# A change to a kernel

A Trainium2 kernel in raw Bass. Each change is traced through the code before it is run; then its result is given, and at the end why.

## The inputs

From the reference program:

~~~python
D_MODEL = 1024
BATCH = 1
SEQ = 512
DEPTH = 1
N_MIXERS = 2
EXPAND = 2
BRANCH = EXPAND * D_MODEL
EPS = 1e-6
DA_HEAD = 64
DA_HEADS = BRANCH // (2 * DA_HEAD)
DA_VDIM = 2 * DA_HEAD
Q_BLOCK = 128
S5_GROUP = 16
S5_GROUPS = BRANCH // S5_GROUP
S5_STATE = 64
S5_CHUNK = 128
DT_MIN = 1e-3
DT_MAX = 1e-1
POOL_WINDOWS = (2, 4, 8, 16)
POOL_GROUPS = len(POOL_WINDOWS)
POOL_GROUP_DIM = D_MODEL // 8
POOL_WIDTH = POOL_GROUPS * POOL_GROUP_DIM
DN_HEAD_DIM = 128
DN_HEADS = D_MODEL // 128
DN_WIDTH = DN_HEADS * DN_HEAD_DIM
CONV_WIDTH = 4
CHUNK = 64
FFN_HIDDEN = ((8 * D_MODEL // 3) + 127) // 128 * 128
N_SUBLAYERS = 3
RMS_EPS = 1e-6
L2_EPS = 1e-6
MIX_IN_SIZES = (POOL_WIDTH, DN_WIDTH, DN_WIDTH, DN_WIDTH, DN_WIDTH, DN_HEADS, DN_HEADS, D_MODEL, D_MODEL)
MIX_IN_WIDTH = int(sum(MIX_IN_SIZES))
MIX_IN_SPLITS = tuple(int(s) for s in np.cumsum(MIX_IN_SIZES)[:-1])
_drawn_inputs = setup_inputs
def setup_inputs(seed=0):
    out = dict(first_inputs(seed))
    for name, value in second_inputs(seed + 1).items():
        if name != "x":
            out[name + "_2"] = value
    return out
def setup_inputs(seed=0):
    import zlib
    import numpy as np
    out = dict(_drawn_inputs(seed))
    spreads = {}
    factors = {'l0_norm_g': 3.021,
     'l0_q_norm_g': 5.514,
     'l0_k_norm_g': 7.018,
     'l0_lam_q1': 200.0,
     'l0_lam_k2': 3.317,
     'l0_head_norm_g': 5.757,
     'ada_b_2': 7.054,
     'norm_g_2': 3.883,
     'a_log_2': 3.242,
     'dn_norm_g_2': 23.126,
     'pool_scale_2': 12.499}
    for name, (base, spread) in spreads.items():
        noise = np.random.default_rng([zlib.crc32(name.encode()), seed]).standard_normal(out[name].shape)
        drawn = base * np.exp(spread * noise) if base else spread * noise
        out[name] = __import__('jax').numpy.asarray(drawn.astype(out[name].dtype))
    for name, factor in factors.items():
        out[name] = (out[name] * factor).astype(out[name].dtype)
    return out
~~~

## The kernel

This version passes the check below. Parts that the changes do not touch are left out, as marked.

~~~python
from contextlib import ExitStack
import numpy as np
import concourse.bass as bass
from concourse import mybir
F32 = mybir.dt.float32
F32R = mybir.dt.float32r
ACT = mybir.ActivationFunctionType
ALU = mybir.AluOpType
T = 512
D = 1024
HEADS = 16
DNH = 8
FFN = 2816
LAM0 = 0.8 - 0.6
SLOT = 1024
NRAW = 4
NSPL = 3
# ... lines 18 to 22 left out
    at = 0
# ... lines 24 to 31 left out
NCONST = _place(CONST, [
    ("one1024", 128), ("one", 128), ("eps", 1), ("ident", 128), ("dist", 512), ("tri", 128), ("mneg", 128),
# ... lines 34 to 36 left out
def shape_constants():
    c = np.zeros((128, NCONST), np.float32)
    def put(name, a):
        at, n = CONST[name]
        c[:, at:at + n] = a
# ... lines 42 to 44 left out
    put("dist", np.where(dist >= 0, -dist, -BIG).astype(np.float32))
    f = np.arange(128)[None, :]
    put("ident", (p == f))
    put("tri", (p <= f))
    put("mneg", np.where(p <= f, 0.0, -BIG))
    put("bd64", (p // 64 == f // 64) / 64.0)
    put("one1024", 1.0 / 1024)
    put("one128", 1.0 / 128)
    put("one", 1.0)
    for g, w in enumerate((2, 4, 8, 16)):
        at = CONST["prec"][0] + 16 * g
        c[:, at:at + 16] = 1.0 / np.minimum(np.arange(1, 17), w)
    put("eps", 1e-6)
# ... lines 58 to 68 left out
class Tile:
    def __init__(self, kind, src, bank, rhs, freed, **more):
        self.kind, self.src, self.bank, self.rhs, self.freed, self.more = kind, src, bank, rhs, freed, more
        self.name, self.row, self.nk, self.col, self.cols = src
        self.slots = []
        self.done = 0
class Waits:
    def __init__(self, e):
        self.e, self.seen = e, {}
    def wait_ge(self, sem, value):
        if self.seen.get(id(sem), 0) < value:
            self.e.wait_ge(sem, value)
            self.seen[id(sem)] = value
def src(name, col, nk=8, row=0, cols=128):
    return (name, row, nk, col, cols)
# ... lines 84 to 90 stand in the diff
    def __init__(self):
        self.steps, self.slots, self.count, self.moves = [], [], {}, {}
        self.h_lasts = {}
        self.lagged = []
        self.attention()
        self.end_lag()
        self.out0()
        self.ffn(0, "ffn1_w_in_2", "ffn1_w_out_2")
        self.mixer()
        self.ffn(2, "ffn2_w_in_2", "ffn2_w_out_2")
        self.out_norm()
    def end_lag(self):
        for _, j in self.lagged:
            self.add("split", j=j)
        self.lagged = None
    def sig(self, name):
        self.count[name] = self.count.get(name, 0) + 1
        return self.count[name]
    def now(self, name):
        return (name, self.count.get(name, 0))
    def add(self, what, **d):
        self.steps.append((what, d))
        return d
# ... lines 114 to 119 left out
    def mm(self, t, k):
        if k % 8 == 0 and len(t.slots) == k // 8:
            self.slot(t, k)
        self.add("mm", t=t, k=k)
        if k == t.nk - 1:
            t.done = t.slots[-1] + 1
            self.add("out_" + t.kind, t=t, done=t.done, **t.more)
        if k % 8 == 7 or k == t.nk - 1:
            if self.lagged is None:
                self.add("split", j=t.slots[k // 8] + NSPL)
            else:
                self.lagged.append([SPLIT_LAG[t.slots[0] % 3], t.slots[k // 8] + NSPL])
        if self.lagged:
            if self.lagged[0][0] == 0:
                self.add("split", j=self.lagged.pop(0)[1])
            else:
                self.lagged[0][0] -= 1
    def steps_of(self, t):
        for k in range(t.nk):
            self.mm(t, k)
# ... lines 140 to 144 left out
    def fed(self, i):
        stage = i >= FED_FIRST
        later = i + FED_BUFS[stage]
        self.add("fed", i=i, next=later if later < (FED_FIRST, NFED)[stage] else None, fed=self.sig("fed"))
# ... lines 149 to 154 left out
    def raw(self, n, c):
        self.add("raw", n=n, c=c, rh=self.sig("rh"), rl=self.sig("rl"))
# ... lines 157 to 161 left out
    def raw_start(self, n, t0, t1, t2=None):
        tiles = [t for t in (t0, t1, t2) if t is not None]
        self.slot(t0, 0)
        self.slot(t1, 0)
        for k in range(8):
            if k == 2:
                self.last_square()
                self.raw(n, 7)
            if k == 6:
                self.shift_sum(n, len(tiles))
            if k < 7:
                self.add("mm", t=t0, k=k)
            if k == 6:
                self.add("mm", t=t0, k=7)
            self.add("mm", t=t1, k=k, raw=self.sig("rm") if k < 7 else None)
        if t2 is not None:
            self.slot(t2, 0)
            for k in range(8):
                self.add("mm", t=t2, k=k)
# ... lines 181 to 187 stand in the diff
        self.add("norm_c", n=n, c0=first, c1=8, rs=rs, raw=t1)
        self.add("split", j=t1.slots[0] + NSPL)
        for name in ("nv", "nh", "nl"):
            self.count[name] = self.count.get(name, 0) + 8
        self.raw_outs = [lambda i=i, t=t: self.add("out_" + t.kind, t=t, done=t.done, raw=i, rs=rs, last=tiles[-1].done,
                                                   shb=self.shb, **t.more) for i, t in enumerate(tiles)]
        if n == 2:
            return
        for i, out in enumerate(self.raw_outs):
            if i == 2:
                self.add("split", j=t2.slots[0] + NSPL)
# ... lines 199 to 208 stand in the diff
        elif c == 0:
            free = ("sqa", self.count.get("sqa", 0) + 1)
        else:
            free = ("sqa", self.sig("sqa"))
            d["sqa"] = free[1]
# ... lines 214 to 227 stand in the diff
        tiles = [tq, tk, tv, tq1]
# ... lines 229 to 250 stand in the diff
        mm(tq1, *range(8))
# ... lines 252 to 267 stand in the diff
        sig, add = self.sig, self.add
# ... lines 269 to 275 stand in the diff
        def tile(kind, col, bank=None, **d):
            return Tile(kind, src("l0_w_in", col), pb.take()[1] if bank is None else bank, "h", None, n=0, **d)
        def qk(h, w):
            m = n_qk[0]
            n_qk[0] += 1
            d = dict(m=m, free=qk_free[m % 4], sum_free=sq_free[m % 2], qe=sig("qe"), sq=sig("sq"), sqh=sig("sqh"))
            d["lo_free"] = 0
            if w:
                st[h]["q"]["after"] = d
            st[h]["qk"[w]] = d
            t = tile("qk", 2048 * w + 128 * h, d=d)
            t.freed = ("qe", d["qe"])
            return t
# ... lines 289 to 294 left out
        def vturn(h):
            add("vturn", h=h, bank=mi.take()[1], ve=st[h]["v"]["ve"], vt=sig("vt"), vn=sig("vn"))
# ... lines 297 to 303 left out
        def rstd(h, ho):
            todo = []
            def item(what, hh, sq):
                i = items[0] % 4
                items[0] += 1
                d = dict(what=what, h=hh, sq=sq, bank=mi.take()[1], r=i, free=rs_free[i], sum=sig("sum"), ln=sig("ln"),
                         rx=sig("rx"), rn=sig("rn"))
                rs_free[i] = ("rn", d["rn"])
                todo.append(d)
                return d
            if h is not None:
                for what in "qk":
# ... lines 316 to 319 left out
                    qk_free[a["m"] % 4] = ("rn", d["rn"])
# ... lines 321 to 331 left out
            add("scores", h=h, banks=banks, blocks=blocks, rn=st[h]["rn"], sc=[sig("sc"), sig("sc")], am=blocks[-1]["am"])
        def weigh(h, qb):
            add("weigh", h=h, qb=qb, z=4 * h + qb, ex=8 * h + 2 * qb + 2, w=sig("w"))
        def turnw(h, kb):
            wc = ("wca", sig("wca")) if kb < 3 else ("wcd", sig("wcd"))
            add("turnw", h=h, kb=kb, bank=mi.take()[1], wt=sig("wt"), wc=wc)
        def pv(h):
            st[h]["o"] = add("pv", h=h, bank=mi.take()[1], pv=sig("pv"), oc=sig("oc"), sq=sig("sq"), sqh=sig("sqh"),
                             free=st[h - 1]["osum"] if h else 0)
        def z_early(h):
            m = n_qk[0]
            n_qk[0] += 1
            d = dict(m=m, h=h, free=qk_free[m % 4], zs=sig("zs"), ze=sig("ze"), on=self.on[h])
            qk_free[m % 4] = ("ze", d["ze"])
# ... lines 346 to 351 stand in the diff
            def put(step, fn, *a):
                small.setdefault(step, []).append((fn, a))
            p, dd, o3 = i - 1, i - 2, i - 3
            if 0 <= p < HEADS:
                put(SCHED["rstd"], rstd, p, None)
            if 0 < i < HEADS:
                put(SCHED["lo"][0], sq_lo, i, "q")
            if i < HEADS:
                if i:
                    put(SCHED["lo"][1], sq_lo, i, "k")
            if o3 >= 0:
# ... lines 363 to 369 stand in the diff
                put(SCHED["v"], vturn, p)
                put(SCHED["table"], lambda h: add("table", h=h), p)
                for step, qbs in SCHED["c" if p else "c0"]:
                    put(step, scores, p, qbs)
                for qb in range(4):
                    put(SCHED["w" if p else "w0"][qb], weigh, p, qb)
            if 0 <= dd < HEADS:
                for kb in range(4):
                    put(SCHED["d"][kb], turnw, dd, kb)
                put(SCHED["pv"], pv, dd)
            step = 0
            def run(step):
                for fn, a in small.get(step, []):
                    fn(*a)
            tiles = []
            if i < HEADS:
                tiles = [lambda: qk(i, 0), lambda: qk(i, 1), lambda: v(i)]
                if i == 0:
                    first = [qk(0, 0), qk(0, 1), v(0), qk(1, 0)]
                    for t in first:
                        t.rhs = "r"
                    start = self.first_tiles(*first)
                    sq_lo(0, next(start))
                    sq_lo(0, next(start))
                    next(start)
                    tiles = []
                elif i == 1:
                    while step < 8:
                        run(step)
                        step += 1
# ... lines 400 to 406 stand in the diff
                for _ in self.steps_of(make()):
                    run(step)
                    step += 1
            while step < 24:
                run(step)
                step += 1
        self.pb01 = pb
    def out0(self):
        sig, add = self.sig, self.add
        add("fold0", rn=self.count["rn"])
        z_free = [("gl", 0)] * 4
        zr = Ring(range(4))
        for h in range(6, HEADS):
            i, _ = zr.take()
            d = dict(h=h, i=i, free=z_free[i], zs=sig("zs"), zm=sig("zm"), gh=sig("gh"), gl=sig("gl"), on=self.on[h])
# ... lines 422 to 429 left out
        def square(c):
            i, _ = zr.take()
            z_free[i] = self.square(1, c, v=("zb", i), free=z_free[i], acc_free=("gl", self.count["gl"]))
        first = len(self.slots) + 16
        at = {(6, 9): lambda: self.shift_row(1, 0, first), (7, 1): lambda: self.shift_row(1, 1, first + 1),
              (7, 8): lambda: self.shift_row(1, 2, first + 2), (5, 1): lambda: add("mod")}
        for step, c0, c1 in [(84, 0, 2), (90, 2, 4), (95, 4, 5), (101, 5, 6), (117, 6, 7)]:
            at[step // 16, step % 16] = lambda c0=c0, c1=c1: [self.raw(1, c) for c in range(c0, c1)]
        for c in range(8):
            r = sig("xr")
            t = Tile("res0", src("l0_w_out", 128 * c, 16), self.pb01.take()[1], "g", ("xr", r), c=c, xr=r)
            for k in self.steps_of(t):
                if k == 5 and c > 0:
                    square(c - 1)
                if (c, k) in at:
                    at[c, k]()
        self.last_square = lambda: square(7)
    def ffn(self, sub, w_in, w_out):
        sig, add = self.sig, self.add
# ... lines 449 to 464 left out
        if sub == 0:
            add("fed_start", stage=1, done=self.h_lasts[1] + 16, i=FED_FIRST, n=FED_BUFS[1])
# ... lines 467 to 472 left out
        ring, s_free = Ring(range(2)), [("rs", 0)] * 2
        def square(c):
            i, _ = ring.take()
            s_free[i] = self.square(n + 1, c, v=("sq", f, i), free=s_free[i], acc_free=("nl", 8 * n + 8))
        first = len(self.slots) + 24
        for c in range(8):
            r = sig("xr")
            t = Tile("res", src(w_out, 128 * c, 22), pb.take()[1], "a", ("xr", r), c=c, xr=r, sub=sub, f=f, back=None)
            for k in self.steps_of(t):
                if k == 5 and c > 0:
                    square(c - 1)
                    if n == 1:
                        self.raw(2, c - 1)
                if n == 1 and c == 7 and k in (2, 9):
                    self.shift_row(2, k // 9, first + k // 9)
        self.last_square = lambda: square(7)
        if n == 3:
            square(7)
    def mixer(self):
        sig, add = self.sig, self.add
# ... lines 493 to 511 left out
        for t, k in [(ba, k) for k in range(4)] + [(second, k) for k in range(4)] + [(t, k) for k in range(4, 8) for t in (ba, second)]:
            add("mm", t=t, k=k)
        def out(t):
            t.done = t.slots[-1] + 1
            add("out_" + t.kind, t=t, done=t.done, **t.more)
        def split(t):
            add("split", j=t.slots[0] + NSPL)
# ... lines 519 to 521 left out
        split(ba)
        self.raw_outs[1]()
        add("baturn", bank=turn)
        split(second)
# ... lines 526 to 530 left out
        for k in range(8):
            add("mm", t=last, k=k)
# ... lines 533 to 536 left out
        split(last)
# ... lines 538 to 561 left out
        def gd(c, ring):
            i, _ = zr.take()
            d = dict(c=c, i=i, free=z_free[i], gds=sig("gds"))
# ... lines 565 to 720 left out
        B = clock[0]
# ... lines 722 to 741 left out
        def square(c):
            i, _ = zr.take()
            s_free[i] = self.square(3, c, v=("zb3", i), free=s_free[i], acc_free=("hn", 8))
        first = len(self.slots) + 8
        def behind(c):
            square(c)
            self.raw(3, c)
            if 2 <= c < 5:
                self.shift_row(3, c - 2, first + c - 2)
# ... lines 751 to 754 left out
        self.last_square = lambda: square(7)
def model_kernel(nc: bass.Bass, wst, wfd, small_d, const_d, x_d, xd, modd, out_d):
    plan = Plan()
    slots, steps = plan.slots, plan.steps
    with ExitStack() as ctx:
# ... lines 760 to 781 left out
        ps = [ctx.enter_context(nc.psum_tensor(f"ps{i}", [128, 512], F32)) for i in range(8)]
        def C(name, a=0, b=None):
            at, n = CONST[name]
            return cst[:, at + a:at + (n if b is None else b)]
# ... lines 786 to 809 left out
        A = Arena(P1a, "a1", 16640)
        qk_raw, sqr = A.several(4), A.several(2)
        Vn, qn, kn = A.several(2), A.several(2), A.several(2)
# ... lines 813 to 819 left out
        B = Arena(P1b, "b1", 3072)
        zb, row1, acc1 = B.several(4), B(384), B()
        P1b.close()
        P1.close()
        ff = []
        for f in range(2):
            F = ExitStack()
            G = Arena(F, f"gffn{f}", (22 - 6 * (f == 0)) * 1024, F32R)
            if f == 0:
                with ExitStack() as early:
                    E = Arena(early, "fed", 6 * 1024)
                    late_row, late_buf = E(1024), E.several(FED_BUFS[1], 1024)
# ... lines 832 to 835 left out
            A = Arena(F, f"affn{f}", 4992)
            ff.append(dict(aH=aH, aL=aL, sq=A.several(2), rs=A(), tmp=A.several(2), sg=A.several(2),
# ... lines 838 to 844 left out
        A = Arena(M, "a3", 17664)
# ... lines 846 to 851 left out
        Kdr, rB, vB, gpb = [W[:, 0:512], W[:, 512:1024]], yab[0:2], yab[2:4], C("dist")
        Mc = ExitStack()
        A = Arena(Mc, "c3", 2056)
        cr, pool_buf = A.several(2, 516), A.several(2)
        Mc.close()
        A = Arena(M, "s3", 2048)
# ... lines 858 to 864 left out
        B = Arena(Mb, "b3", 8192)
        tq = B.several(12)
# ... lines 867 to 869 left out
        A = Arena(ctx, "af", 4608)
# ... lines 871 to 873 left out
        def fed_views(i):
            if i < FED_FIRST:
                at = 1024 + 1024 * (i % FED_BUFS[0])
                return xT[:, at:at + 1024], xT[:, 0:1024]
            return late_buf[i % FED_BUFS[1]], late_row
        s = {name: ctx.enter_context(nc.semaphore("s_" + name)) for name in plan.count}
        for name in ("small", "const", "first", "lam", "hi", "lo", "slot", "th", "rowd", "xb0", "xb1", "csb", "mod", "modd", "saved", "bd", "ba",
                     "bp", "crz", "outs", "dv", "ac", "dn2", "ob", "dso", "dsi", "slv", "dsb", "sba"):
            assert name not in s, name
            s[name] = ctx.enter_context(nc.semaphore("s_" + name))
        s_x = [ctx.enter_context(nc.semaphore(f"s_x{c}")) for c in range(8)]
        s_raw = [ctx.enter_context(nc.semaphore(f"s_raw{i}")) for i in range(NRAW)]
        s_ada = [ctx.enter_context(nc.semaphore(f"s_ada{i}")) for i in range(4)]
        s_pool = [ctx.enter_context(nc.semaphore(f"s_pool{i}")) for i in range(2)]
        def split_views(j):
            raw, at, n = (j % NRAW) * SLOT, (j % NSPL) * SLOT, slots[j][2] * slots[j][4]
            return wr[:, raw:raw + n], wH[:, at:at + n], wL[:, at:at + n]
        def square_view(d):
# ... lines 892 to 898 stand in the diff
            if n == 2:
                return AT[3], Xb[2:4]
            f = ff[n // 2] if n < 4 else None
            return (f["rs"], f["tmp"]) if f else (rs_f, None)
        def raw_views(n):
            if n == 2:
                return rhs["h"]
            if n == 0:
                return r0H, r0L
            a = ff[0]["aH"][0:16] if n == 1 else ff[1]["aH"][16:22] + ff[1]["aL"][0:10]
            return a[0:8], a[8:16]
        def shift_rows(n, i):
            return {1: row1, 2: ff[0]["row"], 3: tq[1]}[n][:, 128 * i:128 * i + 128]
# ... lines 912 to 941 left out
        def _(e):
            w = Waits(e)
            e.dma_start(sml[:], small_d).then_inc(s["small"], 16)
            e.dma_start(cst[:, 0:NFIRST], const_d[:, 0:NFIRST]).then_inc(s["first"], 16)
# ... lines 946 to 956 left out
            def move(what, d):
# ... lines 958 to 964 left out
                elif what == "saved":
                    w.wait_ge(s["nl"], 24)
# ... lines 967 to 986 left out
        def _(e):
            w = Waits(e)
            bank_free = [None] * 8
            def take(b):
                if bank_free[b] is not None:
                    name, value = bank_free[b]
                    w.wait_ge(s[name], value)
                return ps[b]
            def ready(t, k):
                if t.rhs == "r":
                    w.wait_ge(s["rl"], 8 * t.more["n"] + k + 1)
                elif t.rhs == "h":
                    w.wait_ge(s["nl"], 8 * t.more["n"] + k + 1)
                elif t.rhs == "g":
                    w.wait_ge(s["gl"], g_order.index(k) + 1)
                elif t.rhs == "a":
                    w.wait_ge(s["al"], 22 * t.more["f"] + k + 1)
# ... lines 1004 to 1007 left out
            def products(t, k, raw=None):
                j = t.slots[k // 8]
                if k == 0:
                    take(t.bank)
                    bank_free[t.bank] = t.freed
# ... lines 1013 to 1015 left out
                if t.rhs == "r":
                    xh, xl = raw_views(t.more["n"])
                else:
                    xh, xl = (ff[t.more["f"]]["aH"], ff[t.more["f"]]["aL"]) if t.rhs == "a" else rhs[t.rhs]
# ... lines 1020 to 1027 left out
                elif raw is not None:
                    i.then_inc(s["rm"], 1)
            for what, d in steps:
                if what == "mm":
                    products(d["t"], d["k"], d.get("raw"))
                elif what == "shift_sum":
                    b = take(6)
                    bank_free[6] = ("wb", d["wb"])
                    w.wait_ge(s["wb"], d["rows"])
                    for j in range(d["count"]):
                        i = e.matmul(b[:, 2 * j:2 * j + 2], shift_rows(d["n"], j), C("one", 0, 2), start=True, stop=True)
                    i.then_inc(s["modt"], 1)
                elif what == "start":
                    w.wait_ge(s["first"], 16)
                    w.wait_ge(s["lam"], 1)
# ... lines 1043 to 1054 stand in the diff
                        e.matmul(ps[7][:], C("one1024"), square_sum(d["n"]), start=True, stop=False).then_inc(s["stat"], 1)
                        w.wait_ge(s["nsq"], d["nsq"])
                        e.matmul(ps[7][:], C("one1024"), square_view(d), start=False, stop=True).then_inc(s["stat"], 1)
                elif what == "vturn":
                    b = take(d["bank"])
                    bank_free[d["bank"]] = ("vn", d["vn"])
                    w.wait_ge(s["const"], 16)
                    w.wait_ge(s["ve"], d["ve"])
                    for t in range(4):
                        i = e.transpose(b4(b, t), b4(vT0, t), C("ident"))
                    i.then_inc(s["vt"], 1)
                elif what == "rstd":
                    for d in d["items"]:
                        b = take(d["bank"])
                        bank_free[d["bank"]] = ("ln", d["ln"])
# ... lines 1070 to 1075 left out
                elif what == "scores":
                    h = d["h"]
                    for m in range(2):
                        take(d["banks"][m])
                        bank_free[d["banks"][m]] = ("am", d["am"][m])
# ... lines 1081 to 1089 left out
                elif what == "turnw":
                    h, kb = d["h"], d["kb"]
                    b = take(d["bank"])
                    bank_free[d["bank"]] = d["wc"]
                    for qb in range(kb, 4):
                        a = sum(128 * (j + 1) for j in range(qb)) + 128 * kb
                        w.wait_ge(s["w"], 4 * h + qb + 1)
                        i = e.transpose(b4(b, qb - kb), Wr[h % 2][:, a:a + 128], C("ident"))
                    i.then_inc(s["wt"], 1)
                elif what == "pv":
                    h = d["h"]
                    b = take(d["bank"])
                    bank_free[d["bank"]] = ("oc", d["oc"])
                    w.wait_ge(s["vn"], h + 1)
                    for kb in range(4):
# ... lines 1105 to 1108 left out
                        i = e.matmul(b[:, 512 - n:512], b4(Vn[h % 2], kb), WT[:, at:at + n], start=kb == 0, stop=kb == 3)
                    i.then_inc(s["pv"], 1)
                elif what == "pool_mid":
                    g = d["g"]
                    b = take(d["bank"])
                    bank_free[d["bank"]] = ("ya", d["ya"])
# ... lines 1115 to 1117 left out
                elif what == "ba_turn":
                    b = take(d["bank"])
                    bank_free[d["bank"]] = ("bd", 2)
                    w.wait_ge(s["bd"], 1)
                    for t in range(4):
                        i = e.transpose(b[:, 16 * t:16 * t + 16], b4(W, t)[0:16, :], C("ident")[0:16, 0:16])
                    i.then_inc(s["bp"], 1)
                elif what == "decays":
                    b = take(d["bank"])
                    bank_free[d["bank"]] = ("bd", 5)
                    w.wait_ge(s["bd"], 4)
                    e.matmul(b[:, 0:32], C("tri"), gg, start=True, stop=True)
                    e.matmul(b[:, 32:64], C("one"), gg, start=True, stop=True).then_inc(s["bp"], 1)
                elif what == "pool_out":
                    c, k = d["c"], d["k"]
                    if k == 0:
                        take(d["bank"])
                        bank_free[d["bank"]] = ("m1", d["m1"])
# ... lines 1136 to 1140 left out
                elif what == "l2_sum":
                    b = take(d["bank"])
                    bank_free[d["bank"]] = ("l2l", d["l2m"])
                    w.wait_ge(s["csq"], d["csq"])
                    e.matmul(b[:], C("one"), Xb[d["h"] % 4], start=True, stop=True).then_inc(s["l2m"], 1)
                elif what == "v_turn":
                    b = take(d["bank"])
                    bank_free[d["bank"]] = ("dvn", d["dvn"])
                    w.wait_ge(s["csi"], d["csi"])
                    for t in range(4):
                        i = e.transpose(b4(b, t), b4(VnD[d["h"]], t), C("ident"))
                    i.then_inc(s["dvt"], 1)
                elif what == "prep_x":
                    b, h = take(d["bank"]), d["h"]
                    bank_free[d["bank"]] = ("px1", d["px1"])
                    w.wait_ge(s["bd"], 4)
                    for t in range(4):
                        col = gg[:, 8 * t + h:8 * t + h + 1]
                        i = e.matmul(b4(b, t), col.broadcast_to([128, 128]), C("tri"), start=True, stop=True)
                    i.then_inc(s["pr1"], 1)
                elif what == "prep_k":
                    b, h = take(d["bank"]), d["h"]
                    bank_free[d["bank"]] = ("pa1", d["pa1"])
# ... lines 1164 to 1167 left out
                elif what == "prep_q":
                    b, h = take(d["bank"]), d["h"]
                    bank_free[d["bank"]] = ("pqo", d["pqo"])
# ... lines 1171 to 1174 left out
                elif what == "inv_t":
                    w.wait_ge(s["sba"], 64)
                    for hh in range(4):
                        b = take(d["banks"][hh])
                        bank_free[d["banks"][hh]] = ("ix", d["ix"][hh])
                        for t in range(4):
                            i = e.transpose(b4(b, t), b4(AT[4 * d["g"] + hh], t), C("ident"))
                        i.then_inc(s["it"], 1)
                elif what == "inv_p5":
                    A4 = half8(d["g"])
                    b = take(d["banks"][0])
                    bank_free[d["banks"][0]] = ("i5c", d["i5c"])
# ... lines 1187 to 1193 left out
                elif what == "inv_y5":
                    A4 = half8(d["g"])
                    b, b2 = take(d["banks"][0]), take(d["banks"][1])
                    bank_free[d["banks"][0]], bank_free[d["banks"][1]] = ("iy", d["iy"][1]), ("ixx", d["ixx"])
# ... lines 1198 to 1205 left out
                elif what == "inv_p6":
                    A4 = half8(d["g"])
                    w.wait_ge(s["ixx"], d["ixx"])
                    for m in range(2):
                        b = take(d["banks"][m])
                        bank_free[d["banks"][m]] = ("i7a", d["i7a"]) if m == 0 else ("i7d", d["i7d"])
# ... lines 1212 to 1216 left out
                elif what == "inv_y6":
                    A4 = half8(d["g"])
                    w.wait_ge(s["iy"], 2 * d["g"] + 2)
                    for m in range(2):
                        b = take(d["banks"][m])
                        bank_free[d["banks"][m]] = ("yua", d["yua"]) if m == 0 else ("yud", d["yud"])
# ... lines 1223 to 1228 left out
                elif what == "rec_k":
                    b = take(d["bank"])
                    bank_free[d["bank"]] = ("kd", d["kd"][3])
                    w.wait_ge(s["l2n"], 8)
                    for hh in range(4):
                        i = e.transpose(b4(b, hh), b4(kT[4 * d["g"] + hh], d["t"]), C("ident"))
                    i.then_inc(s["kdt"], 1)
                elif what == "rec_r":
                    g, t = d["g"], d["t"]
                    b = take(d["bank"])
                    bank_free[d["bank"]] = ("rr", d["rr"][3])
# ... lines 1240 to 1243 left out
                elif what == "rec_v":
                    g, t = d["g"], d["t"]
                    b = take(d["bank"])
                    bank_free[d["bank"]] = ("vv", d["vv"])
# ... lines 1248 to 1256 left out
                elif what == "rec_s":
                    g = d["g"]
                    b = take(d["bank"])
                    bank_free[d["bank"]] = ("st", d["st"][3])
# ... lines 1261 to 1265 left out
                elif what == "rec_o":
                    g, t = d["g"], d["t"]
                    b = take(d["at"])
                    bank_free[d["at"]] = ("hn", d["hn"])
# ... lines 1270 to 1277 left out
                elif what == "head_sum":
                    b = take(d["bank"])
                    bank_free[d["bank"]] = ("hl", d["hl"])
                    w.wait_ge(s["hq"], d["hq"])
                    e.matmul(b[:], C("one128"), Xb[d["i"]], start=True, stop=True).then_inc(s["hm"], 1)
        @block.vector
        def _(e):
# ... lines 1285 to 1300 left out
            for what, d in steps:
                if what == "split":
                    if d["j"] < len(slots):
                        raw, hi, lo = split_views(d["j"])
                        w.wait_ge(s["hi"], d["j"] + 1)
                        lo_of(lo, raw, hi, "lo")
                elif what == "start":
                    w.wait_ge(s["small"], 16)
                    own(e.tensor_scalar(kg8, S("qg"), 0.125, None, ALU.mult, ALU.bypass))
                    own(e.tensor_scalar(gh, S("hg"), 1.0 - LAM0, None, ALU.mult, ALU.bypass))
                    e.tensor_tensor(lp[:, 0:1], S("lam", 0, 1), S("lam", 1, 2), ALU.mult)
                    e.tensor_tensor(lp[:, 1:2], S("lam", 2, 3), S("lam", 3, 4), ALU.mult).then_inc(s["lam"], 1)
                    w.wait_ge(s["lam"], 3)
                    own(e.tensor_tensor(lam, lame[:, 0:1], lame[:, 1:2], ALU.subtract))
                    own_done()
                    e.tensor_scalar(lam, lam, LAM0, None, ALU.add, ALU.bypass).then_inc(s["lam"], 1)
                    own(e.tensor_scalar(csil, csil, 1.0, None, ALU.add, ALU.bypass))
                    own_done()
                    own(e.reciprocal(csil, csil))
                    own_done()
                    e.tensor_tensor(csil, csil, S("c"), ALU.mult).then_inc(s["lam"], 1)
                elif what == "norm":
# ... lines 1323 to 1328 stand in the diff
                        w.wait_ge(s["slot"], t.done)
                        w.wait_ge(s["rs"], d["rs"])
                        e.tensor_tensor(qk_raw[d2["m"] % 4], ps[t.bank][:], norm_views(0)[0], ALU.mult).then_inc(s["qe"], 1)
                elif what == "raw":
                    n, c = d["n"], d["c"]
                    xh, xl = raw_views(n)
                    w.wait_ge(s["rh"], d["rh"])
                    if n == 0:
                        w.wait_ge(s["small"], 16)
                        w.wait_ge(s_x[c], 16)
                    e.scalar_tensor_tensor(xl[c], X[c], scale_col(n, c), xh[c].bitcast(F32),
                                           ALU.mult, ALU.subtract).then_inc(s["rl"], 1)
                elif what == "shift_row":
                    n, j = d["n"], d["slot"]
                    v, acc = split_views(j)[0], shift_rows(n, d["i"])
                    w.wait_ge(s_raw[j % NRAW], 16 * (j // NRAW + 1))
                    own(e.tensor_scalar(acc, v[:, 0:128], shift_col(n, 0), None, ALU.mult, ALU.bypass))
                    for k in range(1, 8):
                        own_done()
                        i = e.scalar_tensor_tensor(acc, v[:, 128 * k:128 * k + 128], shift_col(n, k), acc, ALU.mult, ALU.add)
# ... lines 1349 to 1354 left out
                elif what == "norm_c":
                    n, c0, c1 = d["n"], d["c0"], d["c1"]
                    rs, tmp = norm_views(n)
                    w.wait_ge(s["rs"], d["rs"])
                    for c in range(c0, c1 + 1):
                        if c < c1:
                            if c >= 2:
                                w.wait_ge(s["nl"], 8 * n + c - 1)
                            e.scalar_tensor_tensor(tmp[c % 2], X[c], scale_col(n, c), rs, ALU.mult, ALU.mult).then_inc(s["nv"], 1)
                        if c > c0:
                            w.wait_ge(s["nh"], 8 * n + c)
                            v, hi, lo = tmp[(c - 1) % 2], c5(hH, c - 1), c5(hL, c - 1)
                            if n == 0:
                                lo_of(lo, v, hi, "nl")
                            else:
                                e.scalar_tensor_tensor(lo, v, shift_col(n, c - 1), hi.bitcast(F32),
                                                       ALU.add, ALU.subtract).then_inc(s["nl"], 1)
                elif what == "out_gate":
                    t = d["t"]
                    if t.rhs == "r":
                        w.wait_ge(s["slot"], t.done)
                        w.wait_ge(s["rs"], d["rs"])
                        e.tensor_tensor(ff[d["f"]]["sg"][d["j"] % 2], ps[t.bank][:], norm_views(d["n"])[0],
                                        ALU.mult).then_inc(s["gr"], 1)
                elif what == "out_v":
# ... lines 1380 to 1385 stand in the diff
                        e.tensor_copy(vT0, ps[t.bank][:]).then_inc(s["ve"], 1)
                elif what == "vturn":
                    w.wait_ge(s["vt"], d["vt"])
                    if d["h"] >= 2:
                        w.wait_ge(s["pv"], d["h"] - 1)
                    e.tensor_copy(Vn[d["h"] % 2], ps[d["bank"]][:]).then_inc(s["vn"], 1)
                elif what == "rnd":
                    w.wait_ge(s["const"], 16)
                    e.tensor_copy(rnd[0], C("bd64")).then_inc(s["rnd"], 1)
                    e.tensor_copy(rnd[1], C("one128")).then_inc(s["rnd"], 1)
                elif what == "sq_lo":
                    j = d["j"]
                    w.wait_ge(s["sqh"], d["sqh"])
                    lo_of(sq_lo[j], sqr[j // 2], sq_hi[j], "sql")
# ... lines 1400 to 1496 left out
                elif what == "out_up":
                    t, f, j = d["t"], ff[d["f"]], d["j"]
# ... lines 1499 to 1501 left out
                    if t.rhs == "r":
                        own(e.tensor_tensor(v, ps[t.bank][:], norm_views(d["n"])[0], ALU.mult))
                        own_done()
                        e.scalar_tensor_tensor(v, v, shb[:, 2 * d["raw"]:2 * d["raw"] + 1], f["sg"][j % 2],
# ... lines 1506 to 1517 left out
                elif what == "out_pool":
                    t, g = d["t"], d["g"]
                    wd, cur, k, step = (2, 4, 8, 16)[g], AT[g % 2], 0, 1
                    if t.rhs == "r":
                        w.wait_ge(s["slot"], t.done)
                        w.wait_ge(s["rs"], d["rs"])
# ... lines 1524 to 1532 left out
                    own(e.tensor_tensor(cur[:, 0:16], cur[:, 0:16], C("prec", 16 * g, 16 * g + 16), ALU.mult))
# ... lines 1534 to 1604 left out
                elif what == "prep_x":
# ... lines 1606 to 1609 left out
                    for t in range(4):
                        col = 8 * t + h
                        i = e.scalar_tensor_tensor(b4(QK[h], t), b4(ps[d["bank"]], t), ngc[:, col:col + 1], C("mneg"), ALU.add, ALU.add)
# ... lines 1613 to 1691 left out
                    e.scalar_tensor_tensor(dst[:, :, 128 * t:128 * t + 128], v3(ps[d["at"]][:]), S("dn_g"), v3(Xb[d["i"]]),
                                           ALU.mult, ALU.mult).then_inc(s["hn"], 1)
# ... lines 1694 to 1711 left out
        def _(e):
# ... lines 1713 to 1715 left out
            for what, d in steps:
                if what == "split":
                    if d["j"] < len(slots):
                        j = d["j"]
                        raw, hi, lo = split_views(j)
                        w.wait_ge(s_raw[j % NRAW], 16 * (j // NRAW + 1))
                        w.wait_ge(s["slot"], j - NSPL + 1)
                        hi_of(hi, raw, "hi")
# ... lines 1724 to 1729 left out
                elif what == "square":
                    n, c = d["n"], d["c"]
                    if n == 0:
                        w.wait_ge(s_x[c], 16)
                        w.wait_ge(s[d["free"][0]], d["free"][1])
                    else:
# ... lines 1736 to 1738 left out
                        w.wait_ge(s[d["free"][0]], d["free"][1])
                    e.activation(square_view(d), X[c], ACT.Square).then_inc(s["nsq"], 1)
                elif what == "norm":
                    w.wait_ge(s["stat"], d["stat"])
                    e.activation(rs_f, ps[7][:], ACT.Ln, bias=C("eps")).then_inc(s["ac"], 1)
                    w.wait_ge(s["ac"], 5)
                    e.activation(rs_f, rs_f, ACT.Exp, scale=-0.5).then_inc(s["rs"], 1)
                elif what == "raw":
# ... lines 1747 to 1758 left out
                elif what == "norm_rs":
                    n, rs = d["n"], norm_views(d["n"])[0]
                    w.wait_ge(s["first"], 16)
                    w.wait_ge(s["stat"], d["stat"])
                    e.activation(rs, ps[7][:], ACT.Ln, bias=C("eps")).then_inc(s["ac"], 1)
                    w.wait_ge(s["ac"], n + 1)
                    e.activation(rs, rs, ACT.Exp, scale=-0.5).then_inc(s["rs"], 1)
                elif what == "norm_c":
                    n = d["n"]
                    tmp = norm_views(n)[1]
                    if n:
                        w.wait_ge(s["slot"], plan.h_lasts[n])
                    for c in range(d["c0"], d["c1"]):
                        if n == 2 and c < 7:
                            w.wait_ge(s["rm"], 7 * (n - 1) + c + 1)
                        elif n == 2:
                            w.wait_ge(s["slot"], d["raw"].done)
                        w.wait_ge(s["nv"], 8 * n + c + 1)
                        if n == 0:
                            hi_of(c5(hH, c), tmp[c % 2], "nh")
                        else:
                            e.activation(c5(hH, c), tmp[c % 2], ACT.Identity, bias=shift_col(n, c)).then_inc(s["nh"], 1)
                elif what == "out_qk":
                    t, d = d["t"], d["d"]
                    m = d["m"]
                    if t.rhs == "h":
                        w.wait_ge(s["slot"], t.done)
                        w.wait_ge(s[d["free"][0]], d["free"][1])
# ... lines 1787 to 1795 left out
                elif what == "rstd":
                    if d["load"]:
                        e.preload_act_table_set("natural_log_exp_and_others")
                    for a in d["items"]:
                        w.wait_ge(s["sum"], a["sum"])
                        w.wait_ge(s[a["free"][0]], a["free"][1])
                        e.activation(rsr[a["r"]], ps[a["bank"]][:], ACT.Ln, bias=C("eps")).then_inc(s["ln"], 1)
# ... lines 1803 to 1821 left out
                elif what == "pv":
                    w.wait_ge(s["oc"], d["oc"])
                    if d["free"]:
                        w.wait_ge(s["sum"], d["free"])
# ... lines 1826 to 1828 left out
                elif what == "out_ze":
                    t, d = d["t"], d["d"]
                    w.wait_ge(s["slot"], t.done)
                    w.wait_ge(s[d["free"][0]], d["free"][1])
# ... lines 1833 to 1836 left out
                elif what == "out_z":
# ... lines 1838 to 1840 left out
                    if d["free"][1]:
                        w.wait_ge(s["gl"], d["free"][1])
# ... lines 1843 to 1848 left out
                elif what == "out_gate":
                    t, f, j = d["t"], ff[d["f"]], d["j"]
# ... lines 1851 to 1854 left out
                    if t.rhs == "r":
                        w.wait_ge(s["gr"], d["gr"])
                        w.wait_ge(s["wb"], d["shb"])
                        e.activation(v, v, ACT.Silu, bias=shb[:, 2 * d["raw"]:2 * d["raw"] + 1]).then_inc(s["fg"], 1)
                    else:
                        e.activation(v, ps[t.bank][:], ACT.Silu).then_inc(s["fg"], 1)
                elif what == "out_up":
                    f, j = ff[d["f"]], d["j"]
# ... lines 1863 to 1923 left out
                elif what == "l2":
                    e.preload_act_table_set("natural_log_exp_and_others")
                    for a in d["items"]:
                        v = Xb[a["h"] % 4]
                        w.wait_ge(s["l2m"], a["l2m"])
                        e.activation(v, ps[a["bank"]][:], ACT.Ln, bias=C("eps")).then_inc(s["l2l"], 1)
# ... lines 1930 to 1972 left out
                elif what == "head_sum":
# ... lines 1974 to 1976 left out
                    e.activation(Xb[d["i"]], ps[d["bank"]][:], ACT.Ln, bias=C("eps")).then_inc(s["hl"], 1)
# ... lines 1978 to 1990 left out
                elif what == "out_gd":
                    t, d = d["t"], d["d"]
                    w.wait_ge(s["slot"], t.done)
                    w.wait_ge(s[d["free"][0]], d["free"][1])
# ... lines 1995 to 2000 left out
        def _(e):
# ... lines 2002 to 2015 left out
            for what, d in steps:
                if what == "square" and d["n"] > 0:
                    c, acc, v = d["c"], square_sum(d["n"]), square_view(d)
                    if c == 0:
                        first = v
                    elif c < 7:
                        w.wait_ge(s["nsq"], d["nsq"])
                        if c == 1:
                            w.wait_ge(s[d["acc_free"][0]], d["acc_free"][1])
                        else:
                            w.wait_ge(s["sqa"], d["sqa"] - 1)
                        e.tensor_tensor(acc, first if c == 1 else acc, v, ALU.add).then_inc(s["sqa"], 1)
                elif what == "table":
# ... lines 2029 to 2032 left out
                    e.tensor_scalar(Th, C("dist"), float(np.float32(2.0 ** (-8.0 * (h + 1) / HEADS))), None,
                                    ALU.mult, ALU.bypass).then_inc(s["th"], 1)
                elif what == "fed_start":
                    c_row = fed_views(d["i"])[1]
                    if d["stage"] == 0:
# ... lines 2038 to 2040 left out
                        w.wait_ge(s["nl"], d["nl"])
# ... lines 2042 to 2084 left out
def pack_small(i):
# ... lines 2086 to 2088 left out
    def put(name, a):
        at, n = SMALL[name]
        s[:a.shape[0], at:at + n] = a
    put("l0_g", cols(i["l0_norm_g"]))
    put("qg", np.tile(i["l0_q_norm_g"], 2)[:, None])
    put("kg", np.tile(i["l0_k_norm_g"], 2)[:, None])
    put("hg", i["l0_head_norm_g"][:, None])
    put("lam", np.stack([i["l0_lam_q1"], i["l0_lam_k1"], i["l0_lam_q2"], i["l0_lam_k2"]], 1))
    put("ng", cols(i["norm_g_2"]))
    put("ada_b", cols(i["ada_b_2"]))
    put("c", cols(i["c_2"]))
    put("conv", cols(i["conv_w_2"]))
    put("pool_scale", cols(i["pool_scale_2"]))
    put("dn_g", cols(i["dn_norm_g_2"]))
    put("fg", cols(i["final_g_2"]))
    put("alog", np.tile(i["a_log_2"].reshape(1, 8), (128, 1)))
    put("dtb", np.tile(i["dt_bias_2"].reshape(1, 8), (128, 1)))
# ... lines 2106 to 2134 left out
~~~

## The check

Each version is built for the chip and then run in the instruction-level simulator with its race detector on. The run must end, and the outputs must be finite and agree with the reference within bounds. A version can fail by a data race, a semaphore race, a deadlock, NaN or inf, wrong values, a read of memory that it has not written, or a refusal by the build. The simulator fills memory that was never written with NaN and refuses most reads of bytes that still belong to an earlier tile.

## Change 1, to the kernel above

~~~diff
--- before.py
+++ after.py
@@ -84,7 +84,7 @@
 NFED = 72
 FED_FIRST = 16
 FED_BUFS = (3, 4)
-FED_STEP = 22
+FED_STEP = 5
 ADA = [src("ada_w_2", j, 8, 0, 1) for j in range(9216)]
 POOLW = [src("pool_w_2", 0, 1, 128 * g) for g in range(4)] + [src("pool_proj_2", 128 * c, 4) for c in range(8)]
 class Plan:
@@ -181,7 +181,7 @@
         for t in tiles:
             t.done = t.slots[-1] + 1
         rs = self.sig("rs")
-        self.add("norm_rs", n=n, stat=8 + 2 * n, rs=rs)
+        self.add("norm_rs", n=n, stat=2 + 2 * n, rs=rs)
         first = 4 if n == 2 else 5
         self.add("norm_c", n=n, c0=0, c1=first, rs=rs, raw=t1)
         self.add("split", j=t0.slots[0] + NSPL)
@@ -199,10 +199,7 @@
             out()
     def square(self, n, c, **d):
         d.update(n=n, c=c, nsq=self.sig("nsq"))
-        if n == 0:
-            free = ("stat", self.sig("stat"))
-            d["stats"] = [free[1]]
-        elif c == 7:
+        if c == 7:
             d["sqa"] = self.count["sqa"]
             d["stats"] = [self.sig("stat"), self.sig("stat")]
             free = ("stat", d["stats"][1])
@@ -214,14 +211,13 @@
         self.add("square", **d)
         return free
     def out_norm(self):
-        self.add("norm", n=4, stat=16, rs=self.sig("rs"))
+        self.add("norm", n=4, stat=10, rs=self.sig("rs"))
     def chunks(self, n, c0, c1, rs, raw=None):
         self.add("norm_c", n=n, c0=c0, c1=c1, rs=rs, raw=raw)
     def first_tiles(self, tq, tk, tv, tq1):
         free = [("rs", 0)] * 4
-        def chunk(c):
-            self.raw(0, c)
-            free[c % 4] = self.square(0, c, v=("first", c % 4), free=free[c % 4])
+        def square(c):
+            free[c % 4] = self.square(0, c, v=("first", c % 4), free=free[c % 4], acc_free=("rs", 0))
         def mm(t, *ks):
             for k in ks:
                 self.add("mm", t=t, k=k)
@@ -229,22 +225,23 @@
         for t in tiles:
             self.slot(t, 0)
             t.done = t.slots[-1] + 1
-        chunk(0)
-        chunk(1)
+        self.raw(0, 0)
         self.add("split", j=0)
-        mm(tq, 0, 1)
-        chunk(2)
-        chunk(3)
+        for c in range(1, 8):
+            self.raw(0, c)
+        mm(tq, *range(8))
         self.add("split", j=1)
-        mm(tq, 2, 3)
-        for c in range(4, 8):
-            chunk(c)
+        for c in range(4):
+            square(c)
         self.add("split", j=2)
-        mm(tq, 4, 5, 6, 7)
+        for c in range(4, 7):
+            square(c)
         mm(tk, *range(8))
+        square(7)
         mm(tv, *range(8))
-        rs = self.sig("rs")
-        self.add("norm_rs", n=0, stat=8, rs=rs)
+        self.add("split", j=3)
+        self.first_rs = rs = self.sig("rs")
+        self.add("norm_rs", n=0, stat=2, rs=rs)
         self.add("rnd", both=[self.sig("rnd"), self.sig("rnd")])
         for name in ("nv", "nh", "nl"):
             self.count[name] = 8
@@ -252,16 +249,13 @@
         def out(t):
             self.add("out_" + t.kind, t=t, done=t.done, rs=rs, **t.more)
             self.add("split", j=t.slots[0] + NSPL)
-        self.chunks(0, 0, 2, rs)
-        self.add("split", j=3)
         self.add("out_qk", t=tq, done=tq.done, rs=rs, **tq.more)
-        self.chunks(0, 2, 4, rs)
         yield "q"
         out(tk)
-        self.chunks(0, 4, 6, rs)
         yield "k"
-        self.chunks(0, 6, 8, rs)
+        self.chunks(0, 0, 2, rs)
         out(tv)
+        self.chunks(0, 2, 4, rs)
         yield "q1"
         out(tq1)
     def attention(self):
@@ -269,7 +263,7 @@
         pb, mi, sc = Ring([0, 1]), Ring([6, 5, 7]), Ring([2, 3, 4])
         add("start")
         st = [{} for _ in range(HEADS)]
-        qk_free, rs_free = [("rs", 1)] * 4, [("nl", 8)] * 4
+        qk_free, rs_free = [("rs", 1)] * 4, [("rs", 1)] * 4
         sq_free = [0, 0]
         self.on = [0] * HEADS
         n_qk = [0]
@@ -346,6 +340,9 @@
             t = tile("ze", 6144 + 128 * h, d=d)
             t.freed = ("zs", d["zs"])
             return t
+        def raw(t):
+            t.rhs, t.more["rs"] = "r", self.first_rs
+            return t
         small = {}
         for i in range(HEADS + 3):
             small = {k - 24: x for k, x in small.items() if k >= 24}
@@ -363,7 +360,7 @@
                 put(SCHED["lo"][2] if o3 < HEADS - 2 else 4, sq_lo, o3, "o")
                 put(SCHED["o"] if o3 < HEADS - 2 else 9, rstd, None, o3)
             if i == 1:
-                put(FED_STEP - 3, lambda: add("fed_start", stage=0, nl=8, i=0, n=FED_BUFS[0]))
+                put(20, lambda: add("fed_start", stage=0, nl=8, i=0, n=FED_BUFS[0]))
             if 2 <= i < 2 + FED_FIRST:
                 put(FED_STEP, self.fed, i - 2)
             if 0 <= p < HEADS:
@@ -400,7 +397,9 @@
                     first[3].more["d"]["sum_free"] = sq_free[1]
                     for _ in start:
                         pass
-                    tiles = tiles[1:]
+                    tiles = [lambda make=make: raw(make()) for make in tiles[1:]]
+                    for at, c in (9, 4), (12, 6):
+                        put(at, self.chunks, 0, c, c + 2, self.first_rs)
             else:
                 tiles = [lambda h=h: z_early(h) for h in ((0, 1, 2), (3, 4), (5,))[i - HEADS]]
             for make in tiles:
@@ -892,7 +891,7 @@
             v = d["v"]
             return {"first": lambda: qk_raw[v[1]], "zb": lambda: zb[v[1]], "sq": lambda: ff[v[1]]["sq"][v[2]], "zb3": lambda: zb3[v[1]]}[v[0]]()
         def square_sum(n):
-            return {1: acc1, 2: ff[0]["tmp"][0], 3: tq[0], 4: ff[1]["tmp"][0]}[n]
+            return {0: Vn[0], 1: acc1, 2: ff[0]["tmp"][0], 3: tq[0], 4: ff[1]["tmp"][0]}[n]
         def norm_views(n):
             if n == 0:
                 return row, [c5(t, j) for t in Wr for j in range(2)]
@@ -1043,12 +1042,8 @@
                     e.matmul(ps[5][:, 0:2], C("one")[0:64, :], lp[0:64, :], start=True, stop=True).then_inc(s["lam"], 1)
                     bank_free[5] = ("lam", 3)
                 elif what == "square":
-                    if d["n"] == 0:
+                    if d["c"] == 7:
                         w.wait_ge(s["first"], 16)
-                        w.wait_ge(s["nsq"], d["nsq"])
-                        e.matmul(ps[7][:], C("one1024"), square_view(d), start=d["c"] == 0, stop=d["c"] == 7).then_inc(s["stat"], 1)
-                        bank_free[7] = ("rs", 1)
-                    elif d["c"] == 7:
                         take(7)
                         bank_free[7] = ("rs", d["n"] + 1)
                         w.wait_ge(s["sqa"], d["sqa"])
@@ -1323,6 +1318,14 @@
                     w.wait_ge(s["rs"], d["rs"])
                     for c in range(8):
                         e.scalar_tensor_tensor(ob[c], X[c], scale_col(4, c), rs_f, ALU.mult, ALU.mult).then_inc(s["ob"], 1)
+                elif what == "square" and d["n"] == 0:
+                    c, acc, v = d["c"], square_sum(0), square_view(d)
+                    if c == 0:
+                        first = v
+                    elif c < 7:
+                        w.wait_ge(s["nsq"], d["nsq"])
+                        w.wait_ge(s["sqa"], d["sqa"] - 1)
+                        e.tensor_tensor(acc, first if c == 1 else acc, v, ALU.add).then_inc(s["sqa"], 1)
                 elif what == "out_qk":
                     t, d2 = d["t"], d["d"]
                     if t.rhs == "r":
@@ -1380,6 +1383,8 @@
                     t, d = d["t"], d["d"]
                     w.wait_ge(s["slot"], t.done)
                     if t.rhs == "r":
+                        if d["h"]:
+                            w.wait_ge(s["vt"], d["h"])
                         e.tensor_tensor(vT0, ps[t.bank][:], norm_views(0)[0], ALU.mult).then_inc(s["ve"], 1)
                     else:
                         w.wait_ge(s["vt"], d["h"])
~~~

### Trace

1. Hunks in order.
- `FED_STEP` goes from 22 to 5.
- `raw_start`: the `norm_rs` target becomes `2 + 2 * n`.
- `square`: the n = 0 special case goes, so n = 0 uses `sqa` and two `stat` increments.
- `out_norm`: `stat=10`.
- `first_tiles`: raw pieces, squares, splits 0 to 3 and matmuls are reordered; only chunks 0 to 4 stay; `first_rs` is kept.
- `rs_free` starts at `("rs", 1)`.
- A new `raw(t)` helper turns a tile into an "r" tile.
- `fed_start` sits at step 20.
- Head 1's remaining two tiles become "r" tiles; chunks 4 to 8 move to steps 9 and 12.
- `square_sum(0)` is `Vn[0]`.
- The tensor queue does two matmuls into bank 7 for n = 0.
- The vector queue gains the n = 0 adds.
- `out_v` in raw form gains a `vt` wait.

2. `stat` arithmetic. Each `square` with c = 7 signs `stat` twice, n = 0 included. After n = 0 the count is 2, then 4, 6, 8, 10. `2 + 2 * n` gives 2, 4, 6, 8, and the final norm asks for 10. Every target equals its group's count.

3. `sqa` for n = 0. c = 0 takes `free = ("sqa", 1)` without signing; c = 1 to 6 sign 1 to 6; c = 7 records `sqa` = 6. Square c = 4 rewrites `qk_raw[0]` after `sqa` ≥ 1, and the c = 1 add that reads it makes that increment. c = 5 waits 1, c = 6 waits 2, c = 7 waits 3, each the add that read its slot. The initial `("rs", 0)` is no wait and the slots are fresh.

4. Vector adds. At c = 1, `nsq` ≥ 2 covers both inputs and the `sqa` wait is 0. At c = 2, `sqa` ≥ 1 orders the read of `acc` after the previous write; at c = 6 it is 5. The Trainium skill says program order alone does not make a same-engine read-after-write safe on VectorE, and this wait supplies it. The gpsimd branch requires `d["n"] > 0`, so no increment is doubled. Its n = 1 adds come after an `acc_free` wait on `gl`, long after these.

5. Bank 7. `take(7)` finds None, and `bank_free[7]` becomes `("rs", 1)`. The tensor queue waits `first`, `sqa` ≥ 6, then `nsq` ≥ 8, with `start` on one matmul and `stop` on the other. `Ln` waits `stat` ≥ 2. The ring `mi` reuses 7 only behind `rs` ≥ 1. No overlap.

6. Does `Vn[0]` collide with its proper use? `vturn(0)` writes it after `vt` ≥ 1, whose transpose follows the bank-7 matmuls on the tensor queue. The TensorE page has matmuls finishing in program order, and the vector queue has also waited `rs` for the first outputs. That holds.

7. Deadlock in the opening? Tensor order is tq, tk, square 7, tv, tq1. Scalar: raw 0, split 0, raw 1 to 7, split 1, squares 0 to 3, split 2, squares 4 to 6, square 7, split 3, `norm_rs`. Split 3 waits `slot` ≥ 1, which is tq, and tq needs only split 0 and `rl` 1 to 8. tk needs split 1. Square 7 needs the adds, which precede split 3 on the vector queue. If tv reuses tq's bank it waits for `qe` 1, hence `rs` 1, hence the two square matmuls, already issued ahead of tv. tq1 may wait `qe` 2, from a vector output ahead of its remaining dependence. Splits 4, 5, 6 wait `slot` 2, 3, 4, which are tk, tv, tq1. No cycle.

8. Moving chunks 4 to 8 behind head 0's early work: `rstd(0)` may run before `nl` = 8, so the old first `free` could have blocked the scalar queue. `("rs", 1)` is met already. Did the old wait protect bytes? The old order let tq1's output read `row` after `nl` 8, so `nl` 8 could not have protected `row`. Squares in `qk_raw` are covered by `rs`. The allocation of `rsr` is left out, so nothing further can be said.

9. Chunk buffers. c = 4 and 5 use `tmp[0]`, `tmp[1]`, both in `Wr[0]`. c = 4 waits `nl` ≥ 3, the reader of c = 2's value; c = 6 waits 5. Scalar waits `nv` 5 to 8 and vector waits `nh` 5 to 8 at the same plan positions, so they progress together. `Wr[0]` is also head 0's weights; does `weigh` at i = 1 come before step 12? The `SCHED["w0"]` values are left out. This remains open.

10. Head 1's tiles. Steps 0 to 7 run first, then `qk(1, 1)` takes 8 to 15 and `v(1)` 16 to 23. `t.more["n"]` is 0, so `ready` waits `rl` up to 8. `rs` now reaches the output through `**t.more`, with no duplicate keyword, since `out(...)` passes `rs=` only for the first four tiles. The new output is m = 3, writing `qk_raw[3]` for the first time after `rs` ≥ 1; m = 0, 1, 2 took the other slots, so the missing `free` wait is harmless.

11. `v(1)` writes `vT0`, still perhaps being transposed for head 0. The added `w.wait_ge(s["vt"], d["h"])` asks for 1, the same demand as the other branch. `d["h"]` is the key that branch already reads.

12. Does a longer life of `r0H`, `r0L` and `row` meet a writer? In the passing order hH was written with tq1 not ordered before it, so r0 is apart from `hH`. Other aliases are left out. First "h" tiles come at i = 2, after `nl` 8 is planned.

13. `fed_start` at step 20 follows the chunk at step 12, and its `nl` 8 wait covers the last reads of `X`, if `xT` holds it. The first `fed` is at i = 2, step 5, still later; the last at i = 17, still inside the loop. The loaded order stays valid.

14. Operands: the added tensor_tensor has SBUF inputs and output over whole tiles with the same start partition; the matmuls keep bank 7 at 512 columns. Nothing there is refused.

15. Weighing: counts, waits and queue orders all close. The riskiest new access is the late chunk writes into `Wr[0]` beside head 0's weights, where printed lines show the chunks' own semaphore chain but not the schedule. The riskiest fully visible one is the sum in `Vn[0]`, closed by `w.wait_ge(s["sqa"], d["sqa"])` and `vturn`'s `vt` wait. The forecast is a pass, with a race or wrong values from an unseen alias as the remaining risk.

Verdict before the run: it passes the check (chance of passing: 73 in 100).

### Result

The version passed the check.

## Why change 1 passed

A near version deadlocked:

~~~text
DeadlockException: Deadlock detected!
simulate(): machine quiescent with 45 timeline(s) still parked — deadlock:
  core 0 I-10179: parked on SemWait { wait: SyncWait { sync_type: semaphore, id: 117, ant_name: Some("s_rx"), wait_mode: sem_ge_imm, wait_value: Some(1), wait_reg: None }, receive_overhead_ns: 7 }
  core 0 I-13705: parked on SemWait { wait: SyncWait { sync_type: semaphore, id: 113, ant_name: Some("s_nl"), wait_mode: sem_ge_imm, wait_value: Some(8), wait_reg: None }, receive_overhead_ns: 8 }
[cut]
~~~

From that version to this one:

~~~diff
--- before.py
+++ after.py
@@ -264,5 +264,5 @@
         add("start")
         st = [{} for _ in range(HEADS)]
-        qk_free, rs_free = [("rs", 1)] * 4, [("nl", 8)] * 4
+        qk_free, rs_free = [("rs", 1)] * 4, [("rs", 1)] * 4
         sq_free = [0, 0]
         self.on = [0] * HEADS
~~~

The easiest place to break is the first `rstd` for head 0. On the scalar queue it does `w.wait_ge(s[a["free"][0]], a["free"][1])` before its `Ln`. The change plans the chunks for c = 4 to 7 at steps 9 and 12 of i = 1. `nl` reaches 8 only through them: the vector engine makes each increment after `nh`, which the scalar engine makes in `norm_c`.

With `("nl", 8)`, a scalar wait ahead of those chunks waits on its own later work. The near version differs only in that initial value. Its message shows `s_nl` at 8 and `s_rx` at 1 still awaited, so the first `rx` never came. Likely one parked `s_nl` wait is `rstd`'s, but the cut message names no engine, and `fed_start` also waits for `nl` 8. `SCHED["rstd"]` is not printed; the deadlock implies that it precedes the late chunks.

`[("rs", 1)] * 4` holds because `norm_rs` makes that increment earlier in the plan on the same queue. In the kernel before the change all chunks were planned in `first_tiles`, before `rstd`, so `nl` 8 was reachable. The deciding rule comes from the code: a wait must not precede, on its queue, work its increment needs. The skill pages give ScalarE and VectorE strict FIFO queues.

On a chip. No chip run of this version is shown, and a pass in the simulator leaves that open.

The trace in hindsight. The forecast was right. Step 8 decided it: the old first `free` could have blocked the scalar queue, and `("rs", 1)` is met already. It stopped at "could have" and did not follow the `nh`/`nl` loop; the near version's run shows the block is real.

Step 1 is false where it says "only chunks 0 to 4 stay": the calls `(0, 0, 2)` and `(0, 2, 4)` keep c = 0 to 3. The "chunks 4 to 8" of steps 1 and 8 should be c = 4 to 7.

Steps 8, 9 and 12 left the place of `rsr`, `Wr[0]` against `weigh`, and other aliases open on left-out lines. The pass settles them for the simulator's schedule and race detector only. Step 15 ranked `Wr[0]` and `Vn[0]` as riskiest, above the wait that proved decisive.

To carry over. When part of a producer's work is moved later in the plan, check each wait that takes that producer's final count, initial "free" values included, and see whether it now stands on the queue ahead of work that the count needs.
